# A change to a kernel

A Trainium2 kernel in raw Bass. Each change is traced through the code before it is run; then its result is given, and at the end why.

## The inputs

From the reference program:

~~~python
D_MODEL = 2048
BATCH = 1
SEQ = 256
DEPTH = 1
MIX_WIDTH = D_MODEL
FOURIER_WIDTH = MIX_WIDTH // 2
N_FOURIER_GROUPS = 4
FOURIER_GROUP_DIM = FOURIER_WIDTH // N_FOURIER_GROUPS
ATTN_WIDTH = MIX_WIDTH - FOURIER_WIDTH
HEAD_DIM = 128
N_HEADS = ATTN_WIDTH // HEAD_DIM
WINDOW_DILATIONS = ((128, 1), (512, 4), (2048, 16))
D_FF = 4 * D_MODEL
IN_WIDTH = FOURIER_WIDTH + 3 * ATTN_WIDTH
RMS_EPS = 1e-6
CTX_LEN = 256
GRID_W = 64
N_DIR = 2
MIX_WIDTH_2 = D_MODEL
GLA_HEADS = 4
GLA_WIDTH = MIX_WIDTH_2 // 2
GLA_DV = GLA_WIDTH // GLA_HEADS
GLA_DK = GLA_DV // 2
GLA_LR = 16
GLA_NORMALIZER = 16.0
MLSTM_HEADS = 4
MLSTM_WIDTH = MIX_WIDTH_2 - GLA_WIDTH
MLSTM_DV = MLSTM_WIDTH // MLSTM_HEADS
MLSTM_DK = MLSTM_DV // 2
CHUNK = 64
D_FF_2 = 128 * ((8 * D_MODEL // 3 + 127) // 128)
CONV_K = 3
EPS = 1e-6
PROJ_WIDTH = sum(PROJ_SIZES)
PROJ_SPLITS = tuple(int(s) for s in np.cumsum(PROJ_SIZES)[:-1])
_drawn_inputs = setup_inputs
def setup_inputs(seed=0):
    out = dict(first_inputs(seed))
    for name, value in second_inputs(seed + 1).items():
        if name != "x":
            out[name + "_2"] = value
    return out
def setup_inputs(seed=0):
    import zlib
    import numpy as np
    out = dict(_drawn_inputs(seed))
    spreads = {}
    factors = {'norm_mix_g': 3.703,
     'b_mod_2': 2.698,
     'gla_g_norm_2': 3.257,
     'mlstm_g_norm_2': 4.619,
     'conv_b_2': 23.508,
     'norm_mlp_g': 3.173,
     'g_norm2_2': 3.252}
    for name, (base, spread) in spreads.items():
        noise = np.random.default_rng([zlib.crc32(name.encode()), seed]).standard_normal(out[name].shape)
        drawn = base * np.exp(spread * noise) if base else spread * noise
        out[name] = __import__('jax').numpy.asarray(drawn.astype(out[name].dtype))
    for name, factor in factors.items():
        out[name] = (out[name] * factor).astype(out[name].dtype)
    return out
~~~

## The kernel

This version passes the check below. Parts that the changes do not touch are left out, as marked.

~~~python
import numpy as np
import concourse.bass as bass
from concourse import mybir
from contextlib import ExitStack
F32 = mybir.dt.float32
F32R = mybir.dt.float32r
U8 = mybir.dt.uint8
ALU = mybir.AluOpType
ACT = mybir.ActivationFunctionType
AX = mybir.AxisListType
P = 128
TOK = 256
TC = TOK // P
# ... lines 14 to 21 left out
H = 4
DK = 128
DV = 256
LR = 16
DFF2 = 5504
# ... lines 27 to 32 stand in the diff
TW = 1024
LEAD = 4
NBLK = 512
GROUPS1 = 4
PAIRS = ((0, 2, (1, 2)), (3, 2, (4, 6)))
# ... lines 38 to 47 left out
CONST_A = [("ident", P), ("flip", P), ("suf", P), ("pre", P), ("inc_f", P), ("inc_b", P), ("one16", P),
           ("ones", 2)]
CONST_B = [("dft_half", 2 * TOK), ("dft_cos", 2 * 256), ("dft_nsin", 2 * 256), ("dist", 512), ("logcount", 512)]
def offsets(spec):
    out, at = {}, 0
    for name, n in spec:
        out[name] = (at, n)
        at += n
    return out, at
OFF_A, NA = offsets(CONST_A)
# ... lines 58 to 139 left out
class Chain:
    def __init__(self, eng, sem, base=0):
        self.eng, self.sem, self.base, self.k = eng, sem, base, 0
    def link(self, ins):
        self.k += 1
        ins.then_inc(self.sem, 1)
        self.eng.wait_ge(self.sem, self.base + self.k)
# ... lines 147 to 161 left out
def program(nc, t_in, gates_out, out):
# ... lines 163 to 165 left out
    with ctx:
        cur = [16512]
        def at(name, shape, dt, offset=None):
            size = int(np.prod(shape[1:])) * (1 if dt == U8 else 4)
            if offset is None:
                offset = cur[0]
                cur[0] += (size + 63) // 64 * 64
                assert cur[0] <= 229344, (name, cur[0])
            return nc.alloc_sbuf_tensor_at(name, shape, dt, offset=offset)
        ring0 = cur[0]
        raw = at("raw", [P, SLOTS, TW], F32)
        wlo = at("wlo", [P, SLOTS, TW], F32R, ring0)
        whi0 = cur[0]
        whi = at("whi", [P, SLOTS, TW], F32R)
        u0 = cur[0]
        u2 = at("u2", [P, KD, 2, TOK], F32R)
        uhi, ulo = u2[:, :, 0, :], u2[:, :, 1, :]
        u_pair = u2[:, :, :, :].rearrange("p k w t -> p k (w t)")
        h = at("h", [P, TC, D], F32)
        ca = at("ca", [P, NA], F32)
        vec = at("vec", [P, NV], F32)
        cur[0] = 137344
        modT = at("modT", [P, NMODCH, 2], F32)
        stat = at("stat", [P, 8, 4], F32)
        part = at("part", [P, TC, 4], F32)
        bgate = at("bgate", [P, 16], F32)
        levels_at = cur[0]
        levels = at("levels", [P, 2 * LEVELS * P], U8)
        cst = at("cst", [P, 64], F32)
        gate_exp = at("gate_exp", [8, TOK], F32)
        Z = cur[0]
        assert Z == 141440
        K = 1024
        colA = at("colA", [P, 6, KD], F32, 229344 - 640)
        astat = at("astat", [P, NH, 8], F32, 229344 - 256)
        diag0 = at("diag0", [P, TC, P], F32, Z - 1024)
        def z_at(name, shape, dt, off, in_u=False):
            size = int(np.prod(shape[1:])) * 4
            if in_u:
                assert off + size <= 32 * K
                return at(name, shape, dt, u0 + off)
            assert Z + off + size <= 229344 - 640, (name, Z + off + size - 229344)
            return at(name, shape, dt, Z + off)
        z1 = z_at("z1", [P, TC, 4096], F32, 0)
        cb = z_at("cb", [P, NB_], F32, 32 * K)
# ... lines 211 to 217 stand in the diff
        lg = z_at("lg", [P, 2, TC, TOK], F32, 76 * K)
        pT = z_at("pT", [P, 2, 2, TOK], F32, 80 * K)
        sqx = z_at("sqx", [P, TC, D], F32, 0)
        tpv = z_at("tpv", [P, 2, 512], F32, 24 * K)
# ... lines 222 to 244 left out
        mvc = z_at("mvc", [P, TC, H, DV + 2], F32, 16 * K)
        zl = z_at("zl", [P, 10, TC, 512], F32, 0)[:, :, :, :].rearrange("p n t c -> p t n c")
        mv = z_at("mv", [P, TC, H, DV + 2], F32, 40 * K)
# ... lines 248 to 253 left out
        S0 = z_at("S0", [P, 2, H, DV], F32, 57 * K)
        CN = z_at("CN", [P, 2, H, 258], F32, 65 * K)
# ... lines 256 to 270 left out
        ebend = z_at("ebend", [P, 2, H], F32, small + 640)
# ... lines 272 to 275 left out
        rst = z_at("rst", [P, 4, TC, 8], F32, small)
        own = z_at("own", [P, H * TC], F32, small + 1024 + 2048 + 64)
        own_junk = nc.alloc_sbuf_tensor_at("own_junk", [P, P], mybir.dt.bfloat16, offset=Z + small + 768 + 2048)
        EA = z_at("EA", [P, 2, H, TOK], F32, 0, True)
        QZ = z_at("QZ", [P, 2, H, TOK], F32, 8 * K, True)
# ... lines 281 to 286 stand in the diff
            GL[2 ** n] = z_at(f"G{2 ** n}", [P, 2, ONE >> n], F32, 8 * K - (4 * K >> (n - 2)), True)[:, :, :]
        S1 = [z_at("S1a", [P, H, DV], F32, 0, True), z_at("S1b", [P, H, DV], F32, 52 * K + 64)]
        kte1 = z_at("kte1", [P, 512], F32, 50 * K + 64)
        rows = z_at("rows", [8, 11, TOK], F32, 20 * K, True)
        qI = at("qI", [P, 3, TOK], F32, whi0 + 16 * K)
        WW = at("WW", [P, 3, 3, P], F32, whi0 + 19 * K)
        identr = at("identr", [P, P], F32R, levels_at + 1024)
        mqT = at("mqT", [P, H, TOK], F32, whi0 + 24 * K)
        mkT = at("mkT", [P, H, TOK], F32, whi0 + 28 * K)
# ... lines 296 to 308 left out
        PSA = ctx.enter_context(nc.psum_tensor("PSA", [P, 8, 512], F32))
# ... lines 310 to 314 left out
        hi_done, lo_done, tile_used = sem("hi_done"), sem("lo_done"), sem("tile_used")
# ... lines 316 to 321 left out
        ld = {n: sem("ld_" + n) for n in ("ident", "x0", "x1", "x2", "vec", "cb", "lev", "xc", "ws", "wlr", "gf", "bl", "gh", "c", "gs", "gt", "out")}
# ... lines 323 to 335 left out
        blk2 = {n: sem(n) for n in (
            "ws_split", "nar_ready", "nar_done", "glr_ready", "glr_done", "dec_ready", "dec_done",
            "abs_done", "row_taken", "gate_done", "gm_done", "row_ready", "suf_ready", "suf_exp", "ke_done", "st_ready",
            "st_done", "w_arg", "wc_ready", "wk_done", "mvc_ones", "cn_ready", "cn_done", "gqt_ready", "gqt_act",
            "dg_done", "cum_ready", "cum_done", "k_upd", "ka_done", "qe_done", "lv_ready",
            "lv_done", "far_done", "kt_ready", "kt_exp", "kt_done", "s1_ready", "s1_done", "go_ready", "go_done",
# ... lines 342 to 344 left out
        B = blk2
        ident = ca[:, OFF_A["ident"][0]:OFF_A["ident"][0] + P]
# ... lines 347 to 362 left out
        GROUPS_OF_NORMS = (slice(4, 6), slice(0, 4), slice(6, 8))
        Y_BLOCKS = (4, 2, 3, 5)
        HOOKS = {0: (0,), 1: (1, 2), 2: (3,), 3: (4, 5), 4: (6,), 5: (7,)}
        HOOKS_X = {-1: (0,), 0: (1,), 1: (2, 3), 2: (4, 5), 3: (6, 7)}
        X_PIECES = (slice(0, 512), slice(512, 1024), slice(1024, D))
# ... lines 368 to 383 left out
        A0, at_ = {}, 0
        for p in STREAMS:
            if p.evac == "up2":
                A0[p.name] = at_
# ... lines 388 to 397 stand in the diff
            return strided(x[:, :, :, :], half * n, [[ONE + L, 2], [2 * L, n // (2 * L)], [1, L]])
        def siblings(lev, half, first):
            L = 2 ** lev
            n = ONE // (2 * L)
            g = GL[L]
            begin, step = (1, 2 * n - 1) if first == 0 else (2 * n + 1, -2 * n - 1)
            return strided(g, half * n + begin, [[step, 2], [2, n // 2], [0, L]])
# ... lines 405 to 414 left out
        def _(sp):
            def load(dst, src, name):
                sp.dma_start(dst, src).then_inc(ld[name], 16)
            def tile(src, p, i, q):
# ... lines 419 to 423 left out
                w = src.shape[-1]
                sp.dma_start(raw[:, n, 0:w], src).then_inc(arrived[n], 16)
# ... lines 426 to 441 left out
            def stream(p):
                def body(i, part):
                    for b in range(p.blocks):
                        for t in range(p.per_block):
                            n = (i * p.blocks + b)
                            if p.evac == "z1":
                                src = t_in["w_in"][n * 8 + t]
                            elif p.name == "out1":
                                src = t_in["w_out"][n * 8 + t]
                            elif p.name == "out2":
                                src = t_in["w_out2"][n * 8 + t]
                            elif p.evac == "up1":
                                src = t_in["w_up"][int(p.name[4:]) * 32 + n * 8 + t]
                            elif p.name.startswith("dn1"):
                                src = t_in["w_down"][int(p.name[4:]) * 32 + n * 8 + t]
                            elif p.evac == "zc":
                                src = t_in["w_in2"][(n + 6) * 8 + t]
                            elif p.evac == "zl":
                                src = t_in["w_in2"][n * 8 + t]
                            elif p.evac == "up2":
                                g = int(p.name[4])
                                src = t_in["w_up2"][(g * 16 + p.dest) * 4 + n * 8 + t]
                            elif p.k == 16:
                                src = t_in["w_down2"][int(p.name[4]) * 32 + n * 8 + t]
                            else:
                                w = min(TW, p.k * NBLK - t * TW)
                                src = t_in["w_down2b"][n, :, t * TW:t * TW + w]
# ... lines 469 to 527 left out
            for t, pieces, on_act in ((0, LAST_0, LAST_0_ACT), (1, LAST_1, LAST_1_ACT)):
                for n, (c0, c1) in enumerate(pieces):
# ... lines 530 to 533 left out
                    sp.dma_start(out[t * P:(t + 1) * P, c0:c1], h[:, t, c0:c1]).then_inc(ld["out"], 16)
            sp.wait_ge(ld["out"], 16 * (len(LAST_0) + len(LAST_1)))
        @block.tensor
        def _(pe):
# ... lines 538 to 637 left out
            def stream(p, u0=None, a0=None, between={}, at_cut=None):
                def body(i, part):
                    first = isinstance(i, int) and i == 0
                    for b in range(p.blocks):
# ... lines 642 to 652 left out
                        for t in range(NG if p.name == "out1" and new else 4 if p.name == "up2_0" and new else 0, p.per_block):
# ... lines 654 to 663 left out
                            else:
                                wh, wl = weights(p, i, b, t)
                                f, half = t // 2, t % 2
# ... lines 667 to 686 left out
            def transposes(j, ns):
                banks = tp_banks(j)
                for n in ns:
# ... lines 690 to 697 left out
                    if n == 4 and j == 4:
                        pe.wait_ge(B["mo_add"], H)
# ... lines 700 to 705 left out
                    for kk in range(2):
                        for t in range(TC):
                            k = 2 * n + kk
                            if j == 4:
                                src = zl[:, t, Y_BLOCKS[k // 4], (k % 4) * P:(k % 4 + 1) * P]
                            elif j == 2:
                                src = xc[:, t, k * P:(k + 1) * P]
                            else:
                                src = h[:, t, k * P:(k + 1) * P]
                            dst = PSA[:, banks[n], kk * TOK + t * P:kk * TOK + (t + 1) * P]
# ... lines 716 to 723 left out
            pe.wait_ge(ld["ident"], 16)
# ... lines 725 to 815 left out
            def gate_matrix_rows(x, bank):
                pe.wait_ge(B["gm_done"], x + 1)
                for kind in range(2):
                    for t in range(TC):
                        dst = PSA[0:8, bank, kind * TOK + t * P:kind * TOK + (t + 1) * P]
# ... lines 821 to 828 left out
            def decay_sum(dst, kind, t, z, start, stop):
                pe.matmul(dst, sumr[:, kind, :], LA_high2[t][:, z, :], start=start, stop=False)
                return pe.matmul(dst, sumr[:, kind, :], LA_low[:, 2 * t + z, :], start=False, stop=stop)
            for z in range(2):
                for t in range(TC):
                    dst = PSA[:, 2 * z + t, :]
                    if z == t:
                        decay_sum(dst, z, t, z, True, False)
                        mm = decay_sum(dst, 2, 1 - t, z, False, True)
                    else:
                        mm = decay_sum(dst, z, t, z, True, True)
                    mm.then_inc(B["suf_ready"], 1)
            for z in range(2):
# ... lines 842 to 849 left out
                if z == 0:
                    pe.wait_ge(B["mr_rev"], 1)
                    for n in range(4):
                        mm = pe.transpose(PSA[:, 7, n * 8:(n + 1) * 8], rows[:, 5 + n // 2, n % 2 * P:(n % 2 + 1) * P], ident[0:8, 0:8])
# ... lines 854 to 870 left out
            def token_decay(z, b0):
                for hd in range(H):
                    for t in range(TC):
                        mm = pe.transpose(PSA[:, b0 + hd // 2, (hd % 2) * TOK + t * P:(hd % 2) * TOK + (t + 1) * P],
                                          LA4(t, z)[:, hd * DK:(hd + 1) * DK], ident)
                mm.then_inc(B["cum_ready"], 1)
            def transposed(blk, b0, done):
                for hd in range(H):
                    for t in range(TC):
                        mm = pe.transpose(PSA[:, b0 + hd // 2, (hd % 2) * TOK + t * P:(hd % 2) * TOK + (t + 1) * P],
                                          zl[:, t, blk, hd * DK:(hd + 1) * DK], ident)
                mm.then_inc(done, 1)
# ... lines 883 to 891 stand in the diff
            def first_state(z):
                pe.wait_ge(B["kt_done"], z + 1)
                for hd in range(H):
                    mm = pe.matmul(PSA[:, hd // 2, (hd % 2) * DV:(hd % 2 + 1) * DV], (kte1 if z else kte)[:, hd * DK:(hd + 1) * DK],
# ... lines 896 to 908 stand in the diff
                    level_scores(lev, half)
            def gate_columns():
                pe.wait_ge(B["mr_rev"], 2)
                for n, row in enumerate((row_own, gate_max[:, 1, :], gate_max[:, 0, :], row_end)):
                    for t in range(TC):
                        mm = pe.transpose(PSA[:, 0, (2 * n + t) * 8:(2 * n + t + 1) * 8], row[:, t * P:(t + 1) * P], ident[0:8, 0:8])
                mm.then_inc(B["gc_ready"], 1)
            def weights_of_head(hd):
# ... lines 917 to 925 left out
                for z in range(2):
                    e = 4 * z + hd
                    pe.matmul(PSA[:, z, 0:384], selr[:, e:e + 1].broadcast_to([P, P]), hl[:, z, 2 * z:2 * z + 3, :], start=True, stop=False)
                    diag = PSA[:, z, 0:TOK] if z else PSA[:, z, P:3 * P]
                    pe.matmul(diag, identr[:, :], maskr[z][:, :].unsqueeze(1).broadcast_to([P, 2, P]), start=False, stop=True).then_inc(B["arg_ready"], 1)
                for z in range(2):
                    e = 4 * z + hd
                    inter = hl[:, z, 0:2, :] if z else hl[:, z, 3:5, :]
                    mm = pe.matmul(PSA[:, 5, z * TOK:(z + 1) * TOK], selr[:, e:e + 1].broadcast_to([P, P]), inter, start=True, stop=True)
# ... lines 935 to 939 left out
            def head_outputs(hd, z):
# ... lines 941 to 945 left out
                elif hd:
# ... lines 947 to 949 left out
                for jc in range(TC):
                    dst = PSA[:, 6 + jc, 0:DV + 2]
                    parts_ = ([(0, 1)] if jc == 0 else [(0, 0), (1, 2)]) if z == 0 else ([(0, 0), (1, 2)] if jc == 0 else [(1, 1)])
                    for n, (t, c) in enumerate(parts_):
                        pe.matmul(dst, WW[:, r % 3, c, :], mv[:, t, hd, :], start=n == 0, stop=False)
                    mm = pe.matmul(dst, qI[:, r % 3, jc * P:(jc + 1) * P], CN[:, z, hd, :], start=False, stop=True)
                mm.then_inc(B["mo_ready"], 1)
            def gated_outputs(t):
                for h2 in range(2):
                    if t == 0:
                        pe.wait_ge(B["go_done"], h2 + 1)
                    for hh in range(2):
                        hd = 2 * h2 + hh
                        dst = PSA[:, 2 + h2, hh * DV:(hh + 1) * DV]
# ... lines 964 to 1001 left out
            pe.wait_ge(B["far_done"], LEVELS - NEAR)
            pe.wait_ge(B["qe_done"], 2 * LEVELS + 2)
# ... lines 1004 to 1007 left out
            pe.wait_ge(B["qi_done"], 2 * H)
            pe.wait_ge(B["sw_done"], 2 * H)
# ... lines 1010 to 1024 left out
        def _(act):
            ch = Chain(act, act_step)
# ... lines 1027 to 1036 left out
            def last_scaled(t, pieces, on_act):
                act.wait_ge(B["inv_done"], TC + t + 1)
                for n in on_act:
                    c0, c1 = pieces[n]
# ... lines 1041 to 1110 left out
            def gated_high(p, i, b):
# ... lines 1112 to 1114 left out
                if w == 2:
                    dst = ahi[:, :, :].rearrange("p (n f) t -> p n f t", f=2)[:, nb + p.dest // 2, :, :]
                else:
                    dst = ahi[:, p.dest:p.dest + 1, :]
                AF(dst, sv[:, 0:w, :], ACT.Copy).then_inc(a_hi, 1)
# ... lines 1120 to 1218 left out
            def sum_squares(s, src):
                for t in range(TC):
# ... lines 1221 to 1227 left out
                    AF(junk[:, :] if src is xc else sqx[:, t, :], src[:, t, :], ACT.Square, accum_out=stat[:, s, t:t + 1]).then_inc(sumsq, 1)
                deviation(s)
            def transposes_hi(j, A, Bc, ns=range(8)):
                banks = tp_banks(j)
                for n in ns:
                    act.wait_ge(tp_ready, 8 * j + n + 1)
                    c0 = P if j == 5 and n == 0 else 0
# ... lines 1235 to 1334 left out
            def masks():
                AF(hl[:, :, :, :].rearrange("p z h c -> p (z h c)"), ident[:, 0:1].broadcast_to([P, 10 * P]), ACT.Copy, scale=0.0).then_inc(B["hl_zero"], 1)
# ... lines 1337 to 1355 left out
            def heads2():
# ... lines 1357 to 1368 left out
                def head_weights(hd):
                    for z in range(2):
# ... lines 1371 to 1374 left out
                        for t in range(TC):
                            c = (slice(0, 2), slice(2, 3))[t] if z == 0 else (slice(0, 1), slice(1, 3))[t]
# ... lines 1377 to 1389 left out
                    act.wait_ge(B["go_ready"], 2 * (1 - t) + h2 + 1)
                    AF(zl[:, t, 6 * h2, :], PSA[:, 2 + h2, :], ACT.Copy).then_inc(B["go_done"], 1)
                def gated_squares(t, h2, m):
                    act.wait_ge(B["go_done"], 2 * (1 - t) + h2 + 1)
                    for n in range(2):
# ... lines 1395 to 1408 stand in the diff
                act.wait_ge(B["gqt_ready"], 2)
                AF(KZ[:, 0, :, :], PSA[:, 2:4, :], ACT.Copy).then_inc(B["gqt_act"], 1)
                for half in range(2):
                    AF(KZ[:, 1, 2 * half:2 * half + 2, :], PSA[:, 2 + half, :], ACT.Copy).then_inc(B["gqt_act"], 1)
                def mixed_keys(lev):
                    L = 2 ** lev
                    for half in range(2):
                        act.wait_ge(B["k_upd"], 2 * lev + half - 1)
                        if lev >= 2:
                            act.wait_ge(B["lv_ready"], 2 * lev + half - 1)
                        AF(KA[:, 2 * half:2 * half + 2, :].rearrange("p e (b s l) -> p s (e b) l", s=2, l=L), active_half(KZ, lev, half), ACT.Copy).then_inc(B["ka_done"], 1)
# ... lines 1420 to 1432 left out
                head_weights(1)
                mixed_keys(4)
                head_squares(0, 0)
                mixed_keys(5)
# ... lines 1437 to 1442 stand in the diff
                forward_output(2)
                p = BY["out2"]
                for t in range(4):
                    split(p, 0, 0, t)
                for h2 in range(2):
                    gated_copy(1, h2)
                head_weights(3)
                table(0, ACT.Sqrt)
                deviations(0)
# ... lines 1452 to 1466 left out
                act.wait_ge(B["mo_ready"], 2 * H)
# ... lines 1468 to 1495 left out
            act.dma_start(ca[:, 0:P], t_in["const_a"][:, 0:P]).then_inc(ld["ident"], 16)
# ... lines 1497 to 1540 left out
        def _(dve):
            ch = Chain(dve, dve_step)
            TT, TS, STT, CP = dve.tensor_tensor, dve.tensor_scalar, dve.scalar_tensor_tensor, dve.tensor_copy
            def evacuate(p, i, b):
                end = p.plus_tiles(p.main_at(b, p.per_block - 1) + 1, i)
                nb = i * p.blocks + b
                ch = Chain(dve, evac_step, E0[p.name] + steps(p) * nb)
# ... lines 1548 to 1578 left out
                elif p.evac == "gres":
# ... lines 1580 to 1592 left out
                    if p.name == "dn2_2":
# ... lines 1594 to 1598 left out
                        TT(hg[:, :, cols], h[:, :, cols], gfin[:, cols].unsqueeze(1).broadcast_to([P, TC, NBLK]), ALU.mult).then_inc(evac_step, 1)
# ... lines 1600 to 1610 left out
            def last_norm(t, pieces, on_act):
# ... lines 1612 to 1616 left out
                for n, (c0, c1) in enumerate(pieces):
                    if n not in on_act:
                        TS(h[:, t, c0:c1], hg[:, t, c0:c1], stat[:, 6, 2 + t:3 + t], None, ALU.mult).then_inc(B["fin_done"], 1)
# ... lines 1620 to 1708 left out
            def gates(x):
# ... lines 1710 to 1712 left out
                CP(sm[:, :, :], PSA[:, 5, 0:64]).then_inc(B["nar_done"], 1)
# ... lines 1714 to 1725 left out
            def gates_end(x):
# ... lines 1727 to 1729 left out
                for z in range(2):
                    ins = CP(gm[:, :, z, 1, 4 * z:4 * z + 4], LAf[:, :, z, :])
                ins.then_inc(B["gm_done"], 1)
            def stream(p, first, between={}, early=0, rest={}):
                def body(i, part):
                    for b in range(p.blocks):
                        for t in range(p.per_block):
# ... lines 1737 to 1745 left out
                            elif t - (p.lead - 1) in parts(p):
# ... lines 1747 to 1749 left out
                                elif isinstance(i, int) and i == 0:
# ... lines 1751 to 1770 left out
                            if p.with_mods(i, part, b):
                                for j, (_, vectors, ops) in enumerate(p.mods):
                                    if t in ops:
                                        mod_sum(p, i, b, j, ops.index(t), vectors)
# ... lines 1775 to 1781 stand in the diff
                dve.tensor_reduce(stat[:, s, 0:2], part[:, :, :], axis=AX.X, op=ALU.add).then_inc(varr, 1)
            def inverse_rms(s):
                dve.wait_ge(stdd, max(s, 1))
                ch.link(dve.reciprocal(stat[:, s, 2:4], stat[:, s, 2:4]))
            def diagonals(s, where):
                for t in range(TC):
                    TS(where[:, t, :], ident, stat[:, s, 2 + t:3 + t], None, ALU.mult).then_inc(diag_done, 1)
            def transposes_lo(j, A, Bc, ns=range(8)):
# ... lines 1790 to 1792 left out
                def shifted(n):
                    dve.wait_ge(tp_val, v0 + n + 1)
                    c0 = P if j == 5 and n == 0 else 0
                    for kk in range(2):
                        k = 2 * n + kk
                        ins = TS(ulo[:, k, c0:TOK], buf[:, n % 2, kk * TOK + c0:(kk + 1) * TOK], Bc[:, k:k + 1], None, ALU.add)
# ... lines 1799 to 1803 left out
                for n in ns:
# ... lines 1805 to 1810 left out
                    c0 = P if j == 5 and n == 0 else 0
                    for kk in range(2):
                        k = 2 * n + kk
                        cols = slice(kk * TOK + c0, (kk + 1) * TOK)
                        dst = ulo[:, k, :] if Bc is None else buf[:, n % 2, cols]
                        ins = STT(dst, PSA[:, banks[n], cols], A[:, k:k + 1], uhi[:, k, c0:TOK], ALU.mult, ALU.subtract)
# ... lines 1817 to 1822 left out
                    elif n > ns[0]:
# ... lines 1824 to 1826 left out
            def modulated(n, scale, who, g):
                m = modT[:, scale * KD:(scale + 1) * KD, who]
                ch.link(STT(colA[:, n, :], m, 1.0, v_(g), ALU.add, ALU.mult))
# ... lines 1830 to 1835 left out
            def mix1():
                dve.wait_ge(ld["cb"], LOADED)
                for s in range(NH + 3):
# ... lines 1839 to 1841 left out
                    if s % 2 == 0 and g < NG:
# ... lines 1843 to 1845 left out
                        CP(AB[:, g % 2, 1, :], PSA[:, 1, 0:TOK]).then_inc(fa_dve, 1)
# ... lines 1847 to 1858 left out
                    if 0 <= hd < NH:
# ... lines 1860 to 1862 left out
                        L = lg[:, hd % 2, :, :]
                        ch.link(STT(L, PSA[:, 5, :], DH ** -0.5, bias[:, :], ALU.mult, ALU.add))
                        dve.tensor_reduce(astat[:, hd, 0:2], L, axis=AX.X, op=ALU.max, negate=True).then_inc(neg_max, 1)
# ... lines 1866 to 1892 left out
            def gate_rows_sum(x, rows, bank):
                dve.wait_ge(B["row_ready"], x + 1)
                CP(rows[:, 0:2, :], PSA[0:8, bank, :]).then_inc(B["row_taken"], 1)
                ch.link(dve.memset(rows[:, 3, :], 0.0))
                ch.link(dve.tensor_tensor_scan(rows[:, 2, :], rows[:, 1, :], rows[:, 3, :], 0.0, ALU.add, ALU.add))
            def own_products(t):
                if t == 0:
                    dve.wait_ge(acc_free, BY["inL"].blk0 + 7)
                for hd in range(H):
                    c = slice(hd * DK, (hd + 1) * DK)
                    n = hd * TC + t
                    ch.link(STT(own_junk[:, :], zl[:, t, 0, c], 2.0 * DK ** -0.5, zl[:, t, 6, c], ALU.mult, ALU.mult, accum_out=own[:, n:n + 1]))
            def gate_rows(part):
                if part == 1:
                    dve.wait_ge(B["row_ready"], 2)
                    CP(gate_in[:, 0:2, :], PSA[0:8, 6, :])
                    ch.link(dve.memset(gate_max[:, 0, :], 0.0))
                    ch.link(dve.tensor_tensor_scan(row_end, row_own, gate_max[:, 0, :], 0.0, ALU.add, ALU.add))
                    ch.link(TT(row_own, gate_in[:, 0, :], row_end, ALU.subtract))
                    ch.link(dve.tensor_tensor_scan(gate_max[:, 0, :], row_own, row_own, mctx[:, 0:1], ALU.max, ALU.max))
                    TS(row_max, gate_max[:, 0, :], -1.0, None, ALU.mult)
                    CP(gate_max[:, 1, :], row_own[:, ::-1])
                    TT(row_end, gate_max[:, 0, :], row_end, ALU.add).then_inc(B["w_arg"], 1)
                else:
                    dve.wait_ge(B["mr_exp"], 2)
                    CP(row_end, gate_max[:, 0, ::-1]).then_inc(B["mr_rev"], 1)
# ... lines 1919 to 1925 left out
            def context_states():
# ... lines 1927 to 1933 left out
                ch.link(TS(rows[:, 4, :], rows[:, 2, :], -1.0, end, ALU.mult, ALU.add))
                keys_to_end(0)
                keys_to_end(1)
                ch.link(TT(rows[:, 4, :], rows[:, 4, :], rows[:, 0, :], ALU.add))
                ch.link(dve.tensor_reduce(mctx[:, 0:1], rows[:, 4, :], axis=AX.X, op=ALU.max))
                ch.link(TT(mctx[:, 0:1], mctx[:, 0:1], end, ALU.max))
# ... lines 1940 to 1943 left out
                CP(rows[:, 6, :], rows[:, 5, ::-1]).then_inc(B["mr_rev"], 1)
                dve.wait_ge(B["wc_ready"], 1)
                ch.link(TS(wcol[:, :, :, :], PSA[:, 7, 0:32].rearrange("p (z t e) -> p z t e", z=2, t=TC), DK ** -0.5, None, ALU.mult))
                for n in range(4):
                    z, t = n // 2, n % 2
                    TT(WK[:, n, :].rearrange("p (e k) -> p e k", e=H), zc[:, t, 1, :].rearrange("p (e k) -> p e k", e=H),
                       wcol[:, z, t, 4 * z:4 * z + 4].unsqueeze(2).broadcast_to([P, H, DK]), ALU.mult).then_inc(B["wk_done"], 1)
                for n in range(1, 8, 2):
                    dve.wait_ge(B["cn_ready"], n + 1)
                    CP(CN[:, n // 4, n % 4, :], PSA[:, 5, 0:DV + 2]).then_inc(B["cn_dve"], 1)
            def decays_low(n):
# ... lines 1955 to 1961 stand in the diff
                    STT(dst, src, DK ** -0.5, GL[1][:, ::-1, half * (ONE // 2):(half + 1) * (ONE // 2)], ALU.mult, ALU.mult).then_inc(B["qe_done"], 1)
                def next_keys(lev, half):
                    if lev == 0:
                        dve.wait_ge(B["gqt_act"], 3)
                        dve.wait_ge(B["lv_ready"], half + 1)
                    else:
                        dve.wait_ge(B["ka_done"], 2 * lev + half - 1)
                    TT(active_half(KZ, lev, half), active_half(KZ, lev, half), siblings(lev, half, 0), ALU.mult).then_inc(B["k_upd"], 1)
                def next_queries(lev, half):
                    dve.wait_ge(B["lv_ready"], 2 * lev + half + 1)
                    TT(active_half(QZ, lev, half), active_half(QZ, lev, half), siblings(lev, half, 1), ALU.mult).then_inc(B["qe_done"], 1)
                def doubled(n):
                    if n == 4:
                        dve.wait_ge(B["k_upd"], 2)
                        dve.wait_ge(B["qe_done"], 4)
                    pairs = GL[n // 2].rearrange("p z (b e) -> p z b e", e=2)
                    ch.link(TT(GL[n], pairs[:, :, :, 0], pairs[:, :, :, 1], ALU.mult))
                def take(lev):
# ... lines 1980 to 1988 stand in the diff
                        ins = TT(ebend[:, z, :], ends[:, z, :, z, 0], ends[:, z, :, z, 1], ALU.mult)
                    ch.link(ins)
                def keys_to_end(z):
                    dve.wait_ge(B["kt_exp"], z + 1)
                    k_ = kte1 if z else kte
                    TT(k_[:, :], k_[:, :], zl[:, z, 6, :], ALU.mult).then_inc(B["kt_done"], 1)
                def first_state(z):
                    dve.wait_ge(B["s1_ready"], z + 1)
                    for hd in range(H):
# ... lines 1998 to 2000 left out
                def gate_columns():
                    dve.wait_ge(B["gc_ready"], 1)
                    CP(gcol[:, :, :, :, :], PSA[:, 0, 0:64]).then_inc(B["gc_done"], 1)
                def value_ones():
# ... lines 2005 to 2012 stand in the diff
                first_queries(1)
                dve.wait_ge(B["dg_done"], 1)
                def keys(lev):
                    next_keys(lev, 0)
# ... lines 2017 to 2031 left out
                def denominators(hd, z):
                    dve.wait_ge(B["mo_ready"], 2 * hd + z + 1)
                    b0 = 6
                    ch.link(STT(hden[:, z, :, 2], PSA[:, b0:b0 + 2, DV], -1.0, gcol[:, 1, z, :, 4 * z + hd], ALU.mult, ALU.max))
                    ch.link(TT(hden[:, z, :, 0], PSA[:, b0:b0 + 2, DV], hden[:, z, :, 2], ALU.max))
                    return dve.reciprocal(hden[:, z, :, 1], hden[:, z, :, 0])
                def backward_output(hd):
                    ch.link(denominators(hd, 1))
                    dve.wait_ge(B["mo_out"], hd + 1)
                    for jc in range(TC):
                        dst = zl[:, jc, (1 if hd < 2 else 7), (hd % 2) * DV:(hd % 2 + 1) * DV]
                        ins = STT(dst, PSA[:, 6 + jc, 0:DV], hden[:, 1, jc, 1:2], dst, ALU.mult, ALU.add)
# ... lines 2044 to 2048 left out
                def inverse(x):
                    dve.wait_ge(B["rs_std"], x + 1)
                    c = GROUPS_OF_NORMS[x]
                    ch.link(dve.reciprocal(rst[:, 2, :, c], rst[:, 1, :, c]))
                def gated(blk):
                    for t in range(TC):
                        for hh in range(2):
                            n = 2 * (blk - 2) + hh
                            c = slice(hh * DV, (hh + 1) * DV)
# ... lines 2058 to 2132 left out
            def norm_2(t):
# ... lines 2134 to 2140 left out
                ch = Chain(dve, evac_step, E0["out2"] + 3 + t)
# ... lines 2142 to 2153 left out
                TS(diag0[:, t, :], ident, stat[:, 5, 2 + t:3 + t], None, ALU.mult).then_inc(diag_done, 1)
# ... lines 2155 to 2178 left out
            for p in STREAMS:
                rest, over = over, {}
                if before is not None and before.evac in ("up1", "up2"):
                    for d, piece in parts(before).items():
# ... lines 2183 to 2185 left out
                        elif d > 1:
# ... lines 2187 to 2198 left out
                elif p.name == "up1_0":
                    first = {p.lead - 1: lambda: (flush(), norm_mlp()), p.lead + 2: mlp_scale}
                elif p.name == "inC":
                    first = {p.lead - 1: flush, p.lead: lambda: (summed(3), inverse_rms(3)), p.lead + 1: lambda: final(3, h_final, (0,)),
                             p.lead + 2: lambda: final(3, h_final, (1,))}
                elif p.name == "out1":
                    first = {-1: flush}
                elif p.name == "inL":
                    first = {t: lambda ns=ns: transposes_lo(3, colA[:, 3, :], shift(0, 0), ns) for t, ns in HOOKS.items()}
                    first[-1] = flush
                elif p.name == "out2":
# ... lines 2210 to 2217 left out
def constants():
    s = np.arange(P)
    t = np.arange(TOK)
    a = {"ident": np.eye(P), "flip": np.eye(P)[::-1], "suf": (s[:, None] > s[None, :]) / 16.0, "pre": (s[:, None] < s[None, :]) / 16.0,
# ... lines 2222 to 2226 left out
    chunks = lambda m: m.reshape(TC, P, -1).transpose(1, 0, 2).reshape(P, -1)
    d = np.abs(t[:, None] - t[None, :])
    count = (d <= 64).astype(int) + (d % 4 == 0) + (d % 16 == 0)
    logcount = np.where(count > 0, np.log(np.maximum(count, 1)), NEG)
# ... lines 2231 to 2239 stand in the diff
    return {"const_a": const_a, "const_b": const_b, "levels": levels}
def token_tiles(w):
    k, n = w.shape
    return np.ascontiguousarray(w.reshape(k // 256, 2, P, n // NBLK, NBLK).transpose(3, 0, 2, 1, 4)).reshape(-1, P, TW)
# ... lines 2244 to 2248 left out
def layout(x, norm_mix_g, w_in, w_fourier, w_out, norm_mlp_g, w_up, w_down, norm_final_g, c_2, ctx_2, c_ctx_2, w_mod_2, b_mod_2,
# ... lines 2250 to 2262 left out
    at, part = 0, {}
    for name, n in (("gq", 512), ("gk", 512), ("gv", 1024), ("gg", 1024), ("lr", 16), ("mq", 512), ("mk", 512), ("mv", 1024),
                    ("mo", 1024), ("mg", 16)):
        part[name] = w[:, at:at + n]
        at += n
# ... lines 2268 to 2273 left out
    ga, gm = np.tile(np.asarray(gla_g_norm_2)[0], H), np.tile(np.asarray(mlstm_g_norm_2)[0], 2)
# ... lines 2275 to 2288 left out
def build(nc, arrays):
    t_in = {n: nc.dram_tensor("in_" + n, a.shape, mybir.dt.from_np(a.dtype), kind="ExternalInput").ap() for n, a in arrays.items()}
# ... lines 2291 to 2301 left out
~~~

## The check

Each version is built for the chip and then run in the instruction-level simulator with its race detector on. The run must end, and the outputs must be finite and agree with the reference within bounds. A version can fail by a data race, a semaphore race, a deadlock, NaN or inf, wrong values, a read of memory that it has not written, or a refusal by the build. The simulator fills memory that was never written with NaN and refuses most reads of bytes that still belong to an earlier tile.

## Change 1, to the kernel above

~~~diff
--- before.py
+++ after.py
@@ -27,6 +27,7 @@
 F2 = DFF2 // P
 NMODCH = 6 * KD
 LEVELS = 7
+SIDE = 64
 NEAR = 5
 NEG = -1.0e30
 SLOTS = 8
@@ -211,7 +212,7 @@
         wf = z_at("wf", [P, NG, 2, 256], F32, 44 * K)
         AB = z_at("AB", [P, 2, 2, TOK], F32, 60 * K)
         nv = z_at("nv", [P, 2, P - 1], F32, 64 * K)
-        lev_in = z_at("lev_in", [P, LEVELS * P], F32, 60 * K)
+        lev_in = z_at("lev_in", [P, NEAR * SIDE], F32, 60 * K)
         re = z_at("re", [P, 2, TOK], F32, 68 * K)
         qk = z_at("qk", [P, 2, 512], F32, 70 * K)
         bias = z_at("bias", [P, 512], F32, 74 * K)
@@ -281,6 +282,7 @@
         KZ = z_at("KZ", [P, 2, H, TOK], F32, 16 * K, True)
         ST = z_at("ST", [P, H, TC, P], F32, 24 * K, True)
         KA = at("KA", [P, H, TOK], F32, whi0)
+        STc = at("STc", [P, H * TC, SIDE], F32, whi0 + 4 * K)
         ONE = H * TOK
         GL = {1: EA[:, :, :, :].rearrange("p z e t -> p z (e t)"), 2: z_at("G2", [P, 2, ONE // 2], F32, 28 * K, True)[:, :, :]}
         for n in range(2, LEVELS):
@@ -388,10 +390,13 @@
                 at_ += p.iters * p.blocks
         def strided(x, offset, dims):
             return bass.AP(x.tensor, x.offset + offset, [list(x.ap[0])] + [list(d) for d in dims])
-        def active(x, lev, hd, t):
+        def active(x, lev, hd, t, b):
             L = 2 ** lev
-            dims = [[2 * L, P // (2 * L)], [ONE + L, 2], [1, L]]
-            return strided(x[:, :, :, :], hd * TOK + t * P, [d for d in dims if d[1] > 1])
+            at_t = hd * TOK + t * P
+            if L == SIDE:
+                return strided(x[:, :, :, :], at_t + (1 - b) * (ONE + L), [[1, L]])
+            dims = [[2 * L, SIDE // (2 * L)], [ONE + L, 2], [1, L]]
+            return strided(x[:, :, :, :], at_t + b * SIDE, [d for d in dims if d[1] > 1])
         def active_half(x, lev, half):
             L = 2 ** lev
             n = ONE // 2
@@ -883,9 +888,10 @@
             def level_scores(lev, half):
                 for hd in (2 * half, 2 * half + 1):
                     for t in range(TC):
-                        c = (hd % 2) * TC + t
-                        keys = (KZ[:, 0, :, :] if lev == 0 else KA[:, :, :])[:, hd, t * P:(t + 1) * P]
-                        mm = pe.matmul(PSA[:, 2 + half, c * P:(c + 1) * P], keys, active(QZ, lev, hd, t), start=True, stop=True)
+                        c = hd * TC + t
+                        for b in range(2):
+                            keys = (KZ[:, 0, :, :] if lev == 0 else KA[:, :, :])[:, hd, t * P + b * SIDE:t * P + (b + 1) * SIDE]
+                            mm = pe.matmul(PSA[b * SIDE:(b + 1) * SIDE, 2 + lev % 2, c * SIDE:(c + 1) * SIDE], keys, active(QZ, lev, hd, t, b), start=True, stop=True)
                 mm.then_inc(B["lv_ready"], 1)
             def key_decay(z):
                 pe.matmul(PSA[:, 4 + z, :], cA("pre" if z else "suf"), LA4(z, z), start=True, stop=True).then_inc(B["kt_ready"], 1)
@@ -896,13 +902,11 @@
                                    zl[:, z, 8 + hd // 2, (hd % 2) * DV:(hd % 2 + 1) * DV], start=True, stop=True)
                 mm.then_inc(B["s1_ready"], 1)
             def level(lev):
-                if lev and lev <= NEAR:
-                    pe.wait_ge(B["lv_done"], lev)
-                elif lev:
-                    pe.wait_ge(B["far_done"], lev - NEAR)
+                if lev < 2:
+                    pe.wait_ge(B["gqt_act"], 2 + lev)
+                else:
+                    pe.wait_ge(B["lv_done"], lev - 1)
                 for half in range(2):
-                    if lev == 0:
-                        pe.wait_ge(B["gqt_act"], 2 + half)
                     pe.wait_ge(B["qe_done"], 2 * lev + half + 1)
                     if lev:
                         pe.wait_ge(B["ka_done"], 2 * lev + half - 1)
@@ -1395,14 +1399,20 @@
                         squares(t, 2 * h2 + n, m + n)
                 def take_far(lev):
                     L = 2 ** lev
-                    act.wait_ge(B["lv_done"], NEAR)
                     act.wait_ge(B["lv_ready"], 2 * lev + 2)
-                    src = PSA[:, 2:4, :].rearrange("p b (c j) -> p (b c) j", j=P)
-                    dst = ST[:, :, :, :].rearrange("p e t j -> p (e t) j")
+                    src = PSA[:, 2 + lev % 2, :].rearrange("p (c j) -> p c j", j=SIDE)
                     for p0 in range(0, P, L):
                         other = p0 + L if p0 // L % 2 == 0 else p0 - L
-                        ins = AF(dst[p0:p0 + L, :, other:other + L], src[p0:p0 + L, :, other:other + L], ACT.Copy)
+                        c0 = other % SIDE
+                        ins = AF(STf[p0:p0 + L, :, other:other + L], src[p0:p0 + L, :, c0:c0 + L], ACT.Copy)
                     ins.then_inc(B["far_done"], 1)
+                STf = ST[:, :, :, :].rearrange("p e t j -> p (e t) j")
+                def take_near():
+                    act.wait_ge(B["lv_done"], NEAR)
+                    side = 2 ** NEAR
+                    for p0 in range(0, P, side):
+                        c0 = p0 % SIDE
+                        AF(STf[p0:p0 + side, :, p0:p0 + side], STc[p0:p0 + side, :, c0:c0 + side], ACT.Copy)
                 for z in range(2):
                     act.wait_ge(B["cum_ready"], z + 1)
                     AF(EA[:, z, :, :], PSA[:, 6 - 2 * z:8 - 2 * z, :], ACT.Exp, scale=1.0 / 16.0).then_inc(B["cum_done"], 1)
@@ -1437,6 +1447,7 @@
                 forward_output(1)
                 head_weights(2)
                 mixed_keys(6)
+                take_near()
                 take_far(5)
                 head_squares(1, 2)
                 take_far(6)
@@ -1775,7 +1786,7 @@
                 turns(dve, p, body, unrolled=p.name == "inC", after_first=(lambda: gates_end(NARROW[p.name])) if p.name in NARROW else masks_as_bytes if p.name == "in1" else None)
             def masks_as_bytes():
                 dve.wait_ge(ld["lev"], 16)
-                ch.link(CP(levels[:, 0:LEVELS * P], lev_in[:, :]))
+                ch.link(CP(levels[:, 0:NEAR * SIDE], lev_in[:, :]))
             def summed(s):
                 c = list(SUMMED.values()).index(s)
                 dve.wait_ge(sq_part, 8 * (c + 1))
@@ -1955,7 +1966,6 @@
                 dve.wait_ge(B["la_high"], 5)
                 TT(LA_low[:, n, :], LA[:, n * 512:(n + 1) * 512], LA_high2[n // 2][:, n % 2, :], ALU.subtract).then_inc(B["la_low"], 1)
             def heads2():
-                STf = ST[:, :, :, :].rearrange("p e t j -> p (e t) j")
                 def first_queries(half):
                     dst = QZ[:, :, 2 * half:2 * half + 2, :].rearrange("p y e t -> p y (e t)")
                     src = PSA[:, half, :].unsqueeze(1).broadcast_to([P, 2, ONE // 2])
@@ -1980,9 +1990,9 @@
                     dve.wait_ge(B["lv_ready"], 2 * lev + 2)
                     if lev:
                         dve.wait_ge(B["lv_done"], lev)
-                    mask = levels[:, lev * P:(lev + 1) * P].unsqueeze(1).broadcast_to([P, 8, P])
-                    src = PSA[:, 2:4, :].rearrange("p b (c j) -> p (b c) j", j=P)
-                    dve.copy_predicated(STf, mask, src).then_inc(B["lv_done"], 1)
+                    mask = levels[:, lev * SIDE:(lev + 1) * SIDE].unsqueeze(1).broadcast_to([P, H * TC, SIDE])
+                    src = PSA[:, 2 + lev % 2, :].rearrange("p (c j) -> p c j", j=SIDE)
+                    dve.copy_predicated(STc[:, :, :], mask, src).then_inc(B["lv_done"], 1)
                 def chunk_ends():
                     ends = GL[P // 2].rearrange("p z (e t b) -> p z e t b", t=TC, b=2)
                     for z in range(2):
@@ -2005,8 +2015,11 @@
                     dve.memset(mv[:, :, :, DV:DV + 2], 1.0).then_inc(B["mv_ones"], 1)
                 p = BY["inL"]
                 dve.wait_ge(tile_used, p.plus_tiles(p.main_at(1, p.per_block - 1) + 1, p.iters - 1))
-                diag = ident.unsqueeze(1).broadcast_to([P, 8, P])
-                TT(STf, diag, own[:, :].unsqueeze(2).broadcast_to([P, 8, P]), ALU.mult).then_inc(B["dg_done"], 1)
+                for b in range(2):
+                    side = slice(b * SIDE, (b + 1) * SIDE)
+                    diag = ident[side, side].unsqueeze(1).broadcast_to([SIDE, H * TC, SIDE])
+                    ins = TT(STc[side, :, :], diag, own[side, :].unsqueeze(2).broadcast_to([SIDE, H * TC, SIDE]), ALU.mult)
+                ins.then_inc(B["dg_done"], 1)
                 dve.wait_ge(B["gqt_ready"], 1)
                 dve.wait_ge(B["cum_done"], 2)
                 first_queries(0)
@@ -2231,9 +2244,9 @@
     b = {"dft_half": chunks(np.concatenate([cos[:, :EVEN], sin[:, 1:P]], axis=1)), "dft_cos": chunks(cos), "dft_nsin": chunks(-sin),
          "dist": chunks(d), "logcount": chunks(logcount)}
     const_b = np.concatenate([b[n] for n, _ in CONST_B], axis=1).astype(np.float32)
-    i, j = s[:, None], s[None, :]
+    i, j = s[:, None] % SIDE, s[None, :SIDE]
     lv = []
-    for n in range(LEVELS):
+    for n in range(NEAR):
         L = 2 ** n
         lv.append((i // (2 * L) == j // (2 * L)) & ((i % (2 * L) < L) != (j % (2 * L) < L)))
     levels = np.concatenate(lv, axis=1).astype(np.float32)
~~~

### Trace

**1. Hunks in order.**
- `SIDE = 64` is added.
- `lev_in` shrinks from 7*128 = 896 to 5*64 = 320 columns.
- `STc` [128, 8, 64] F32 (2048 bytes) is placed at `whi0 + 4 * K`.
- `active` gains `b` and yields 64 columns.
- `level_scores` issues two matmuls of 64 stationary columns per (hd, t), into partitions 0:64 and 64:128 of bank `2 + lev % 2`.
- `level` changes its waits on `gqt_act`, `lv_done` and `far_done`.
- `take_far` reads one bank. The new `take_near` copies `STc` to `ST`, and its call precedes `take_far(5)`.
- `masks_as_bytes`, `take`, the diagonal start and the host masks move to 64 columns.

**2. `lev_in` and the masks.** The host takes `i = s % 64` and `j = s[:64]`. Each level gives [128, 64], and five give [128, 320], which equals `NEAR * SIDE`. `CP(levels[:, 0:320], lev_in)` matches. `identr` starts at byte 1024 of the `levels` area, and the masks now end at byte 320. For lev 0..4, 2L is at most 32, so no near pair crosses a 64 side. The DMA line for `levels` is left out.

**3. Query pattern.**
- Lev 0: offset `at_t + 64b`, dims [2,32],[1025,2], the length-1 dim dropped. That is 64 elements in natural order, direction 0 on even and 1 on odd positions.
- Lev 3: [16,4],[1032,2],[1,8], 64 elements.
- Lev 5: [64,1] is dropped, leaving [1056,2],[1,32], 64 elements.
- Lev 6, b=0: offset 1024+64, direction 1, positions 64..127. Keys 0..63 need exactly those.
- Lev 6, b=1: offset 0, direction 0, positions 0..63, for keys 64..127.

The largest element is 896+1088+63 = 2047, the last one of `QZ`.

**4. Is the new matmul legal?** The output is [64,64] at start partition 0 or 64, the contraction covers 128 partitions from 0, and operands are F32 in SBUF. The Trainium skill's tensor engine page allows output starts at 0/32/64/96, with the column tile following from the output's start. Columns reach c=7, 448:512, so one bank holds everything. `start=True` clears written-bits of the bank in the two quadrants written; neighbouring columns keep their data, and every group is a single matmul, so nothing later accumulates on a cleared bit. The two column tiles occupy disjoint partitions, and the PSUM page allows those in one bank. How the builder derives the tile position is not printed, but no position argument is visible in the other matmuls either.

**5. Bank reuse against readers.** Lev 0 writes bank 2. Could ACT still be copying keys from it? `gqt_act` 1 covers the copy of both banks and 2 covers the second copy of bank 2; PE waits for 2. Lev 1 writes bank 3 after `gqt_act` 3, the bank 3 copy. Lev 2 (bank 2) waits `lv_done` 1, so take(0) is finished. Lev 3 waits 2, lev 4 waits 3, lev 5 (bank 3) waits 4, so take(3) is finished. Lev 6 (bank 2) waits 5, so take(4) is finished. `take_far(5)` reads bank 3 while PE writes bank 2. Both halves of a level share a bank, but `take` and `take_far` wait `2 * lev + 2`, so no reader enters between halves.

**6. What did the removed waits also protect?** `KA` for lev 2 half 0 is overwritten after `lv_ready` 3, which is lev 1 half 0 done; for lev 6 half 1 after 12, lev 5 half 1 done. `KZ[:, 0]` is changed at lev 0 only after `lv_ready` half+1 and `gqt_act` 3. `next_queries` waits `2 * lev + half + 1`. The increment remains once per half, so these counts hold. Level 0 half 1 now needs only `gqt_act` 2, yet its keys come from the copy that gives 1. The work PE does between levels, in lines 964 to 1001, is left out.

**7. Deadlock?** Lev 1 formerly needed `lv_done` 1 and now needs `gqt_act` 3, which lev 0 half 1 already needed. Lev 2..5 need one less. Lev 6 formerly needed `far_done` 1, which itself followed `lv_done` 5; now it needs the latter alone. On ACT, `take_near` waits `lv_done` 5 exactly where `take_far(5)` waited before. No wait became stronger.

**8. `STc` bytes.** It covers whi0+4096..6144, inside ring slot 1. `KA` is 0..4096 and `qI` starts at 16K, so there is no overlap with those. Could the weight ring still be read there? DVE waits `tile_used` for the last tile of `inL` before its first write. Later ACT does `split(p, 0, 0, t)` for four `out2` tiles; `take_near`, the last reader of `STc`, sits earlier on ACT's strict FIFO queue, and DVE's last write precedes it through `lv_done` 5. Slots 4, 5 hold `qI` and `WW`, and `WW` is still needed by `head_weights(3)`, so the four splits belong to the low slots. Allocations in lines 296 to 308 are left out. Whatever sat in slot 1 during `inL` would have met the ring itself.

**9. Diagonal start.** Rows 64:128 take `ident[64:128, 64:128]`, a local identity, times `own[64:128]`. Output and both inputs start in the same quadrant for each b. The two writes fill all 64 columns, zeros included. `dg_done` rises on the second, and take(0) follows `dve.wait_ge(B["dg_done"], 1)`. Is the first write covered? DVE executes its queue strictly FIFO, and the later write's completion comes after the pipe of the first was emptied. take(lev) for lev>0 waits `lv_done` lev.

**10. Does `ST` get every byte?** `ST` is no longer zeroed. `take_near` writes 32x32 blocks at p0 = 0, 32, 64, 96, from `STc` columns 0, 32, 0, 32. `take_far(5)` writes rows 0/32/64/96 to columns 32/0/96/64, sources 32/0/32/0. `take_far(6)` writes rows 0..63 to 64..127 and rows 64..127 to 0..63, source column 0. These tile the 128x128 square exactly, with no gap and no overlap. The values match step 3's column order.

**11. Readers of `ST` and banks 2, 3.** PE waits `far_done` 2, raised by the last copy of `take_far(6)`. `take_near` precedes it on ACT's FIFO, and the earlier DVE read of bank 2 is behind `lv_done` 5. `ST`'s bytes at u0+24K are first written later than before, on ACT, after a DVE chain that follows `tile_used`. `STf` is assigned in the ACT function before either `take_far` or `take_near` is called; DVE's remaining printed uses now name `STc`.

**12. Weighing.** No printed line gives a fault. The riskiest new access is `STc` in ring slot 1, closed by the `tile_used` wait before it and by ACT order before the `out2` splits. Next is the matmul at output partition 64, closed by the legal start values. What is left open is the unseen allocations and PE work between levels. The forecast is that the version passes.

Verdict before the run: it passes the check (chance of passing: 80 in 100).

### Result

The version failed with a data race.

~~~text
RaceCondition: Single-core race (core 0)
WRITE(whi_51) without proper synchronization with prior op READ(STc_145) which is Activation instruction #863, but this WRITE is only synchronized with Activation instructions through #862.
Prior Instruction I-15169 : ACT Activation wait:S[lv_done]>=5 out=[dt.float32@ST_143_set:[[1024, 32], [128, 8], [1, 32]]] in=[dt.float32@STc_145_set:[[512, 32], [64, 8], [1, 32]], 0, 1, 0] func=ActivationFunctionType.Copy 
Current Instruction I-15192 : ACT Activation wait:S[arrived1]>=1008 out=[dt.float32r@whi_51_set+1024:[[8192, 128], [1, 1024]]] in=[dt.float32@raw_49_set+1024:[[8192, 128], [1, 1024]], 0, 1, 0] func=ActivationFunctionType.Copy  update:S[hi_done]++1
~~~

## Trying a fix

The message names two ACT instructions: #863 reads `STc` after `lv_done` >= 5, a copy in `take_near`; the later write is `split` of `out2` into `whi` element 1024, ring slot 1, waiting on `arrived1`. `STc` starts at `whi0 + 4 * K`, exactly slot 1. The write is synchronized only through #862, likely the last `mixed_keys(6)` copy, learned through `ka_done` and `lv_ready`. Step 8 relied on ACT queue order, but the check demands a completion wait even there, as `Chain.link` shows. The change's `STc` placement and read set it off. The repair needs a completed increment behind every `take_near` copy, waited on by ACT before the splits. `far_done` 2, raised by the last `take_far(6)` copy, is such a count; waiting directly before the four splits covers them all, with no new semaphore.

~~~diff
--- before.py
+++ after.py
@@ -1454,4 +1454,5 @@
                 forward_output(2)
                 p = BY["out2"]
+                act.wait_ge(B["far_done"], LEVELS - NEAR)
                 for t in range(4):
                     split(p, 0, 0, t)
~~~

`far_done` reaches 2 only when the last `take_far(6)` copy completes, behind all four `take_near` copies, so the slot 1 write becomes ordered after each `STc` read. Both increments stand earlier on ACT and need nothing from the splits, so no deadlock arises, and no third increment exists to disturb the count. No space changes. The remaining risk is a second hidden fault in `ST`, in banks 2 and 3, or in left-out lines after this point. Chance of passing: 85 in 100.

The patched version passed the check.

The pass confirms that waiting for `far_done` 2 orders the slot 1 write behind the `STc` reads; the patched version was not run on a chip. For the check it cures the fault, with slightly more order than needed: count 1, raised at the end of `take_far(5)`, already follows `take_near`. That #862 belongs to `mixed_keys(6)` stays likely, not proven.

## Why change 1 failed

The deciding rule comes from the message: for this checker, a write over bytes that an earlier compute instruction of the same engine read needs a wait or an explicit drain proving that the read completed. Before the change `ST` lay in the u area and the far copies read PSUM, so none of these reads touched `whi`.

A chip is likely unharmed (not run): the skill pages give ACT a strict FIFO and about 93 ns overlap of back-to-back ACTIVATEs. At least nine lie between the first read and the write: three near copies and six far ones, each 186 ns or more.

On a chip. Only the checker objects to this; by the code and the pages no harm to the result on a chip follows (not run).

The trace in hindsight. Step 8 found the right buffer and slot, then closed the case with "the last reader of `STc`, sits earlier on ACT's strict FIFO queue". Issue order was taken for completion. The printed code spoke against it: `Chain.link` follows each increment with a wait on the same engine, while the `AF` in `take_near` has no `then_inc`, and no printed ACT line waits for `far_done` before the splits. Step 12 repeated the closure as "ACT order before the `out2` splits".

Steps 5 and 10, on bank reuse and on the tiling of `ST`, hold.

To carry over. When a new scratch buffer overlays a ring slot that the same engine later refills, look for a semaphore raised by its last read or by a later compute instruction of that engine and awaited by that engine before the refill, directly or through a chain of waits by way of other engines, or for an explicit drain of that engine between the two; queue order alone does not satisfy this checker.
